# A change to a kernel

A Trainium2 kernel in Tile. Each change is traced through the code before it is run; then its result is given, and at the end why.

## The inputs

From the reference program:

~~~python
D_MODEL = 1024
BATCH = 1
SEQ = 1024
DEPTH = 2
N_MIXERS = 2
HEAD_DIM_A = 64
DIL_GROUPS = ((128, 1), (512, 4), (2048, 16))
HEADS_PER_GROUP_A = 6
N_HEADS_A = HEADS_PER_GROUP_A * len(DIL_GROUPS)
WIDTH_A = N_HEADS_A * HEAD_DIM_A
N_BUCKETS = 32
T5_MAX_DISTANCE = 1024
N_HEADS_B = 16
QK_NOPE_DIM = 64
QK_ROPE_DIM = 32
V_HEAD_DIM = 64
Q_LORA_RANK = 256
KV_LORA_RANK = 128
WIDTH_B = N_HEADS_B * V_HEAD_DIM
IN_B = Q_LORA_RANK + KV_LORA_RANK + QK_ROPE_DIM + WIDTH_B
ROPE_THETA = 10000.0
Q_BLOCK = 128
DEPTH_A = (DEPTH + N_MIXERS - 1) // N_MIXERS
DEPTH_B = DEPTH // N_MIXERS
DEEPNORM_ALPHA = (2.0 * DEPTH) ** 0.25
DEEPNORM_BETA = (8.0 * DEPTH) ** -0.25
LN_EPS = 1e-5
RMS_EPS = 1e-6
NEG_INF = -1e30
DA_HEADS = 4
DA_QK_DIM = 64
DA_V_DIM = 2 * DA_QK_DIM
DA_ROT_DIM = DA_QK_DIM // 4
ROPE_THETA_2 = 500000.0
RET_HEADS = 4
RET_QK_DIM = 32
RET_V_DIM = 2 * RET_QK_DIM
RET_THETA = 10000.0
RET_CHUNK = 128
POOL_GROUPS = 4
POOL_DIM = 64
IN_WIDTH = 2560
D_FF = 2816
def setup_inputs(seed=0):
    out = dict(first_inputs(seed))
    for name, value in second_inputs(seed + 1).items():
        if name != "x":
            out[name + "_2"] = value
    return out
def setup_inputs(seed=0):
    import zlib
    import numpy as np
    out = dict(_drawn_inputs(seed))
    spreads = {}
    factors = {'rel_bias': 8.0, 'ada_b': 8.0, 'b_q_norm': 8.0, 'b_w_uq': 7.866, 'b_kv_norm': 8.0}
    for name, (base, spread) in spreads.items():
        noise = np.random.default_rng([zlib.crc32(name.encode()), seed]).standard_normal(out[name].shape)
        drawn = base * np.exp(spread * noise) if base else spread * noise
        out[name] = __import__('jax').numpy.asarray(drawn.astype(out[name].dtype))
    for name, factor in factors.items():
        out[name] = (out[name] * factor).astype(out[name].dtype)
    return out
~~~

## The kernel

This version passes the check below. Parts that the changes do not touch are left out, as marked.

~~~python
# ... lines 1 to 3 stand in the diff
import concourse.bass as bass
import concourse.bacc as bacc
import concourse.tile as tile
from concourse import bass_utils, mybir
from concourse.masks import make_identity
F32 = mybir.dt.float32
F32R = mybir.dt.float32r
I32 = mybir.dt.int32
AF = mybir.ActivationFunctionType
OP = mybir.AluOpType
AX = mybir.AxisListType
PSUM = bass.MemoryType.PSUM
DRAM = bass.MemoryType.DRAM
P = 128
S = 1024
D = 1024
NT = 8
KT = 8
NEG = -1e30
WA = 1152
DILS = (1, 4, 16)
ALPHA = 4.0 ** 0.25
HB = 16
IN_B = 1440
DFF = 2816
NCT = DFF // P
def host_constants():
# ... lines 31 to 33 left out
    for g, dil in enumerate(DILS):
        for i in range(512):
            off = i - 255
            if abs(off) > 64:
                oh[32, g, i] = 1.0
                continue
            rel = off * dil
# ... lines 41 to 76 left out
    cm = np.where(idx[None, :] <= idx[:, None], 0.0, NEG).astype(f)
# ... lines 78 to 85 left out
class UT:
    def __init__(self, k, name):
        self.hi = [k.ut.tile([P, 4, KT, P], F32R, tag=f"uh{h}", name=f"uh{h}_{name}") for h in range(2)]
        self.lo = [k.ut.tile([P, 4, KT, P], F32R, tag=f"ul{h}", name=f"ul{h}_{name}") for h in range(2)]
    def rhs(self, part, half, kt):
        return (self.hi if part == 0 else self.lo)[half][:, :, kt, :]
    def lhs(self, part, t, kt):
        return (self.hi if part == 0 else self.lo)[t // 4][:, t % 4, kt, :]
class Pools:
    def __init__(self, rest, tags):
        self.rest, self.tags = rest, tags
    def tile(self, shape, dtype, **kw):
        return self.tags.get(kw.get("tag"), self.rest).tile(shape, dtype, **kw)
class TagPool:
    def __init__(self, k, ctx, name, bufs, side):
        self.k, self.ctx, self.name, self.bufs, self.side, self.pools = k, ctx, name, bufs, side, {}
    def reserve(self, *tags):
        for t in tags:
            self.pools[t] = self.k.pool(self.ctx, f"{self.name}_{t}", bufs=self.bufs, side=self.side)
    def tile(self, shape, dtype, **kw):
        t = kw.get("tag") or kw["name"]
        if t.startswith("dconst"):
            return self.pools["dconst"].tile(shape, dtype, **kw)
        if t not in self.pools:
            self.reserve(t)
        return self.pools[t].tile(shape, dtype, **kw)
PASSES = ((1, 0), (0, 0), (0, 1))
class Kern:
    def __init__(self, nc, tc, ins, out):
        self.nc, self.tc, self.i, self.out = nc, tc, ins, out
        self.n = 0
        self.ready = {}
        self.pin = False
        self.ps = Pools(None, {})
    def mm(self, *args, **kw):
        ins = self.nc.tensor.matmul(*args, **kw)
        if self.pin:
            self.tc.keep_in_program_order(ins)
    def tr(self, *args):
        ins = self.nc.tensor.transpose(*args)
        if self.pin:
            self.tc.keep_in_program_order(ins)
    def nm(self, s):
        self.n += 1
        return f"{s}_{self.n}"
    def pool(self, ctx, name, bufs=1, space=None, side="left"):
        kw = {} if space is None else {"space": space}
        if space != DRAM:
            kw["side"] = side
        return ctx.enter_context(self.tc.tile_pool(name=self.nm(name), bufs=bufs, **kw))
    def tags(self, ctx, name, bufs=1, side="left"):
# ... lines 137 to 141 left out
    def pp(self, tag, bufs, shape=None):
        return self.ps.tile(shape or [P, 512], F32, tag=tag, bufs=bufs, name=self.nm(tag))
    def raw(self, shape=None):
        return self.wr.tile(shape or [P, 1024], F32, tag="wr", bufs=5, name=self.nm("wr"))
    def split(self, hi, lo, src, scale=None):
        nc = self.nc
        if scale is None:
            nc.scalar.copy(hi, src)
            nc.vector.tensor_tensor(lo, src, hi.bitcast(F32), OP.subtract)
        else:
            nc.scalar.mul(hi, src, scale)
            nc.vector.scalar_tensor_tensor(lo, src, scale, hi.bitcast(F32), OP.mult, OP.subtract)
    def wsplit(self, hi, lo, raw, eng=None, cut=1):
        self.nc.vector.tensor_copy(hi, raw)
        n = hi.shape[-1] // cut
        for c in range(cut):
            cs = slice(c * n, (c + 1) * n)
            (eng or self.nc.gpsimd).tensor_tensor(lo[..., cs], raw[..., cs], hi[..., cs].bitcast(F32), OP.subtract)
    def bcast_load(self, dst, row):
        self.nc.sync.dma_start(dst, row.partition_broadcast(P))
    def load_w(self, pool, w, c0, n, kts=KT, tag="w", bufs=None, dve=0, cut=1):
        nc = self.nc
        step = min(kts, max(1, 1024 // n))
        res = []
        kw = {} if bufs is None else {"bufs": bufs}
        for k0 in range(0, kts, step):
            m = min(step, kts - k0)
            r = self.raw([P, step, n])
            nc.sync.dma_start(r[:, :m], w[k0 * P:(k0 + m) * P, c0:c0 + n].rearrange("(k p) n -> p k n", p=P))
            hi = pool.tile([P, step, n], F32R, tag=tag + "h", name=self.nm(tag + "h"), **kw)
            lo = pool.tile([P, step, n], F32R, tag=tag + "l", name=self.nm(tag + "l"), **kw)
            eng = nc.vector if dve and (k0 // step) % dve == 0 else nc.gpsimd
            self.wsplit(hi[:, :m], lo[:, :m], r[:, :m], eng, cut)
            res += [(hi[:, j], lo[:, j]) for j in range(m)]
        return res
# ... lines 177 to 188 stand in the diff
        for kt in range(kts):
            for a, b in PASSES:
                self.mm(ps, lhs(b, kt), w[kt][a][:, cols], start=(m == 0), stop=(m == 3 * kts - 1))
                m += 1
    def transposes(self, dst, src, n):
        for k in range(n):
            self.tr(dst[:, k], src[:, k * P:(k + 1) * P], self.ident)
    def to_T(self, src, ut, t):
        for h in range(2):
            ps = self.pp("t", 2, [P, 4, P])
            self.transposes(ps, src[:, h * 512:(h + 1) * 512], 4)
            ks = slice(h * 4, h * 4 + 4)
            self.split(ut.hi[t // 4][:, t % 4, ks], ut.lo[t // 4][:, t % 4, ks], ps)
    def rsqrt(self, y, v, pool, src=None, mul=1.0, eps=0.0):
        nc = self.nc
        t = pool.tile(list(v.shape), F32, tag="rs", bufs=4, name=self.nm("rs"))
        yi = y.bitcast(I32)
        if src is not None:
            nc.vector.tensor_scalar(v, src, mul, eps, OP.mult, OP.add)
        nc.vector.tensor_scalar(yi, v.bitcast(I32), 1, None, OP.arith_shift_right)
        if v.shape[-1] == 1 and len(v.shape) == 2:
            m = pool.tile(list(v.shape), F32, tag="rs2", bufs=4, name=self.nm("rs"))
            nc.vector.tensor_scalar(m, v, -0.5, None, OP.mult)
            nc.vector.tensor_scalar(yi, yi, -1, 0x5F3759DF, OP.mult, OP.add)
            for _ in range(3):
# ... lines 214 to 217 left out
        for _ in range(3):
# ... lines 219 to 221 left out
    def silu2(self, out, src, tmp):
        self.nc.scalar.activation(tmp, src, AF.Tanh, scale=0.5)
        self.nc.vector.scalar_tensor_tensor(out, tmp, 1.0, src, OP.add, OP.mult)
    def rms_rstd(self, src, n, eps, junk, pool):
        nc = self.nc
        ss = pool.tile([P, 1], F32, tag="ss", bufs=4, name=self.nm("ss"))
        nc.scalar.activation(junk, src, AF.Square, accum_out=ss)
# ... lines 229 to 232 left out
    def setup(self, ctx):
        nc = self.nc
        self.cp = self.pool(ctx, "const")
        self.wr = self.pool(ctx, "wraw")
        self.ut = self.pool(ctx, "ut")
        self.dr = self.pool(ctx, "dram", space=DRAM)
        self.ident = self.cp.tile([P, P], F32, name="ident")
        make_identity(nc, self.ident)
        self.xs = [self.dr.tile([S, D], F32, name=f"xs{j}") for j in range(2)]
        self.modd = self.dr.tile([4, 1024], F32, name="modd")
    def transposed_columns(self, dst, rows_ap, nrow, pool):
        nc = self.nc
        t = pool.tile([nrow, P], F32, tag="tc", bufs=2, name=self.nm("tc"))
        nc.sync.dma_start(t, rows_ap)
        ps = self.pp("t", 2)
        self.tr(ps[:, :nrow], t, self.ident[:nrow, :nrow])
        nc.vector.tensor_copy(dst, ps[:, :nrow])
    def phase_A(self, x_in):
        nc, i = self.nc, self.i
        with ExitStack() as ctx:
            self.wp = self.tags(ctx, "wp", bufs=3)
            ut = UT(self, "a")
            cs = self.cp.tile([P, KT], F32, name="cs")
            tvd = self.dr.tile([18, 512], F32, name="tvd")
            tbd = self.dr.tile([18, P, 512], F32, name="tbd")
            with ExitStack() as c0:
                tp = self.tags(c0, "a0", side="right")
                self.psum(c0, "txm")
                c8 = tp.tile([P, KT], F32, name="c8")
# ... lines 262 to 265 left out
                for t in range(NT):
                    xt = tp.tile([P, D], F32, tag="xt", bufs=4, name=self.nm("xt"))
                    nc.scalar.dma_start(xt, x_in[t * P:(t + 1) * P, :])
                    for h in range(2):
                        ps = self.pp("x", 4, [P, 4, P])
                        self.transposes(ps, xt[:, h * 512:(h + 1) * 512], 4)
                        dst = xT[:, h * 4:h * 4 + 4, t * P:(t + 1) * P]
                        if h:
                            nc.scalar.copy(dst, ps)
                        else:
                            nc.vector.tensor_copy(dst, ps)
# ... lines 277 to 281 left out
                cz = tp.tile([P, KT + 1, 256], F32, name="cz")
                nc.gpsimd.memset(cz, 0.0)
                for kt in range(KT + 1):
                    nc.gpsimd.tensor_copy(cz[:, kt, ::17], (cs[:, kt:kt + 1] if kt < KT else self.ones).to_broadcast([P, 16]))
                acc = tp.tile([P, 2, 1024], F32, name="acc")
                mp = self.pp("m", 1, [16, P])
                self.ready[0] = self.load_w(self.wp, i["a_w_in"][0], 0, P)
                def add_rows(j, kt, src, start=False, stop=False):
                    for q in range(8):
                        c = j * 8 + q
                        self.mm(mp, cz[:, kt, c * 16:c * 16 + 16], src[:, q * P:(q + 1) * P],
                                         start=start and c == 0, stop=stop and c == 15)
                KD = 6
                for kt in range(KT):
                    for j in range(2):
# ... lines 297 to 300 left out
                        elif kt == 0:
                            nc.vector.tensor_scalar(acc[:, j], r, cs[:, 0:1], None, OP.mult)
                        else:
                            nc.vector.scalar_tensor_tensor(acc[:, j], r, cs[:, kt:kt + 1], acc[:, j], OP.mult, OP.add)
                for j in range(2):
                    add_rows(j, KT, acc[:, j], stop=True)
                row = tp.tile([16, P], F32, name="row")
                nc.vector.tensor_copy(row, mp)
                mt = self.pp("t", 2)
                self.tr(mt[:, :16], row, self.ident[:16, :16])
                nc.vector.tensor_tensor(mc, mc, mt[:, :16], OP.add)
                for kt in range(KT):
                    xm = tp.tile([P, S], F32, tag="xt", bufs=4, name=self.nm("xm"))
                    nc.vector.tensor_scalar(xm, xT[:, kt], mc[:, 8 + kt:9 + kt], mc[:, kt:kt + 1], OP.mult, OP.add)
                    for h in range(2):
                        hs = slice(h * 512, (h + 1) * 512)
                        nc.scalar.activation(ut.hi[h][:, :, kt], xT[:, kt, hs], AF.Identity,
                                             bias=mc[:, kt:kt + 1], scale=mc[:, 8 + kt:9 + kt])
                        eng = nc.gpsimd if h and kt % 2 else nc.vector
                        eng.tensor_tensor(ut.lo[h][:, :, kt], xm[:, hs].rearrange("p (t n) -> p t n", n=P),
                                          ut.hi[h][:, :, kt].bitcast(F32), OP.subtract)
# ... lines 322 to 324 left out
                nc.vector.memset(rb[32:33, :], NEG)
                nc.scalar.dma_start(rb[:32, :], i["rel_bias"])
                tvs = []
                for g in range(3):
                    ps = self.pp("x", 4)
                    self.mm(ps[:6, :], rb[:, g * 6:(g + 1) * 6], oh[:, g, :], start=True, stop=True)
                    tvs.append(tp.tile([6, 512], F32, tag="tv", bufs=3, name=self.nm("tv")))
                    nc.vector.tensor_copy(tvs[g], ps[:6, :])
                for g in range(3):
                    nc.sync.dma_start(tvd[g * 6:(g + 1) * 6, :], tvs[g])
                    nc.sync.dma_start(tbd[g * 6:(g + 1) * 6],
                                      tvd[g * 6:(g + 1) * 6, None, :].to_broadcast([6, P, 512]))
            self.psum(ctx, "tg")
            c1 = ExitStack()
            self.psum(c1, "", "so")
            ag = self.tags(ctx, "ag")
            lp = Pools(self.tags(c1, "al", side="right"), {t: ag for t in ("sg", "wb", "xs", "o")})
            yT = self.dr.tile([WA, S], F32, name="yTa")
            std = self.dr.tile([3, S, 12], F32, name="std")
            wtd = self.dr.tile([3, 3, 2, S], F32, name="wtd")
# ... lines 345 to 391 stand in the diff
            r = self.raw()
            nc.sync.dma_start(r, i["ada_w"][layer, kt * P:(kt + 1) * P, part * 1024:(part + 1) * 1024])
            if kt == 0:
# ... lines 395 to 400 stand in the diff
            qs = slice(q * 512, (q + 1) * 512)
            ps = self.pp("t", 2)
            self.mm(ps[:1], self.ones, acc[:, qs], start=True, stop=True)
            if part == 1:
                nc.vector.scalar_tensor_tensor(ab[:, qs], ps[:1], 1.0, ab[:, qs], OP.add, OP.add)
            else:
# ... lines 407 to 413 stand in the diff
        def perm(ap):
            return ap.rearrange("p (i d) -> p d i", d=dil)
        def flat(ap):
# ... lines 417 to 496 stand in the diff
                                                   OP.mult, OP.add)
                else:
# ... lines 499 to 550 stand in the diff
        nc.sync.dma_start(st, std[hp].rearrange("(t p) (a g s) -> p t a g s", p=P, a=2, g=3))
        mn = lp.tile([P, NT, 2], F32, tag="st1", bufs=1, name=self.nm("st1"))
        e = lp.tile([P, NT, 2, 3], F32, tag="st2", bufs=1, name=self.nm("st2"))
        z = lp.tile([P, NT, 2, 3], F32, tag="st3", bufs=1, name=self.nm("st3"))
        zz = lp.tile([P, NT, 2], F32, tag="st4", bufs=1, name=self.nm("st4"))
        nc.vector.tensor_reduce(mn, st[:, :, :, :, 0], AX.X, OP.min)
        for g in range(3):
            nc.vector.tensor_tensor(e[:, :, :, g], mn, st[:, :, :, g, 0], OP.subtract)
        nc.scalar.activation(e, e, AF.Exp)
        for g in range(3):
            nc.vector.tensor_tensor(z[:, :, :, g], e[:, :, :, g], st[:, :, :, g, 1], OP.mult)
        nc.vector.tensor_reduce(zz, z, AX.X, OP.add)
        nc.vector.reciprocal(zz, zz)
        for g in range(3):
            nc.vector.tensor_tensor(z[:, :, :, g], e[:, :, :, g], zz, OP.mult)
        for g in range(3):
            for a in range(2):
                nc.sync.dma_start(wtd[hp, g, a, :].rearrange("(t p) -> p t", p=P), z[:, :, a, g])
    def rope_pairs(self, eng, a, b, cos, sin, pool, shp):
# ... lines 570 to 576 left out
    def phase_B(self, ut):
        nc, i = self.nc, self.i
        w_in = i["b_w_in"][0]
        sgd = self.dr.tile([1024, S], F32, name="sgd")
        yT = self.dr.tile([1024, S], F32, name="yTb")
        rd = self.dr.tile([HB, S], F32, name="rdb")
        with ExitStack() as ctx:
            kp = self.tags(ctx, "bk")
            cr = ExitStack()
            rp = self.tags(cr, "bl", side="right")
            lat = [rp.tile([P, 3, S], F32R, name=self.nm("lat")) for _ in range(2)]
            kbuf = [[kp.tile([96, S], F32R, name=self.nm("kb")) for _ in range(2)] for _ in range(4)]
            rope = kp.tile([P, NT, 2, 16], F32, name="rope32")
            nc.sync.dma_start(rope, i["k_rope32"])
            with ExitStack() as c1:
                gp = self.tags(c1, "b1g", bufs=2)
                c0 = ExitStack()
                lp = self.tags(c0, "b1", side="right")
                self.psum(c1, "tn", "g")
# ... lines 596 to 598 left out
                w = self.load_w(lp, w_in, 0, 416, tag="wb", bufs=4)
                for t in range(NT):
                    ps = self.pp("n", 2)
                    self.gemm_N(ps[:, :416], w, slice(0, 416), lambda b, kt: ut.lhs(b, t, kt))
# ... lines 603 to 606 left out
                    for j, (a, n) in enumerate(((0, 256), (256, 128))):
                        nc.scalar.activation(junk[:, :n], ps[:, a:a + n], AF.Square, accum_out=ss[:, j:j + 1])
                        nc.vector.tensor_scalar(ss[:, j:j + 1], ss[:, j:j + 1], 1.0 / n, 1e-6, OP.mult, OP.add)
                    self.rsqrt(rr, ss, lp)
                    for j, (a, n) in enumerate(((0, 256), (256, 128))):
                        nc.vector.scalar_tensor_tensor(c[:, a:a + n], ps[:, a:a + n], rr[:, j:j + 1], gq[:, a:a + n],
                                                       OP.mult, OP.mult)
                    nc.scalar.copy(c[:, 384:416], ps[:, 384:416])
# ... lines 615 to 618 left out
                    self.tr(tp[:32, 3, :], c[:, 384:416], self.ident)
                    ts = slice(t * P, (t + 1) * P)
                    self.split(lat[0][:, :, ts], lat[1][:, :, ts], tp[:, :3])
                    self.split(kbuf[0][0][64:96, ts], kbuf[0][1][64:96, ts], tp[:32, 3])
                c0.close()
                for j in range(8):
                    ps = [self.pp("g", 4) for _ in range(2)]
                    self.gemm_T(self.load_w(gp, w_in, 416 + j * P, P), ut, ps)
                    sg = gp.tile([P, S], F32, tag="sg", bufs=1, name=self.nm("sg"))
                    for h in range(2):
                        th = gp.tile([P, 512], F32, tag="th", bufs=2, name=self.nm("th"))
# ... lines 630 to 635 left out
            parts = [(list(range(a, b)), yb[a:b]) for a, b in ((0, 4), (4, 6), (6, 7), (7, 8))]
            ct = ExitStack()
# ... lines 638 to 640 left out
            with ExitStack() as c2:
                tail = self.mla_heads(c2, cr, lat, kbuf, rope, sgd, yT, rd, begin_tail)
        return self.tail_finish(ct, tail, parts[1:], i["b_w_out"][0], self.xs[0], 1)
    def mla_heads(self, ctx, cr, lat, kbuf, rope, sgd, yT, rd, begin_tail):
        nc, i = self.nc, self.i
        lp = self.tags(ctx, "b2")
# ... lines 647 to 651 left out
        def quad_w(qd):
# ... lines 653 to 659 left out
            vt = self.ut.tile([P, NT, 4, P], F32R, tag=("uh1", "ul1")[qd % 2], name=self.nm("v"))
            quad[qd] = (qr, wv, vt, wq)
        def quad_q(qd, t, ps):
            qr, _, _, wq = quad[qd]
# ... lines 664 to 668 left out
        def quad_v(qd, t, ps):
            _, wv, vt, _ = quad[qd]
# ... lines 671 to 674 left out
        def pair_k(qd, pr, half):
            wv = quad[qd][1]
            hs = slice(half * 512, (half + 1) * 512)
# ... lines 678 to 680 left out
            for a in range(2):
                kb = kbuf[pr * 2 + a]
                self.split(kb[0][0:64, hs], kb[1][0:64, hs], ps[a * 64:(a + 1) * 64])
        def pair_o(j):
            sg = lp.tile([P, S], F32, tag="sgb", bufs=1, name=self.nm("sg"))
            nc.sync.dma_start(sg, sgd[j * P:(j + 1) * P, :])
            pair[j] = (sg, lp.tile([P, S], F32, tag="ob", bufs=2, name=self.nm("o")))
        def head_qT(head, h):
            if h == 0:
                head_q[head] = [lp.tile([96, NT, P], F32R, tag=n, bufs=2, name=self.nm(n)) for n in ("qh", "ql")]
            qh, ql = head_q[head]
# ... lines 692 to 696 left out
        def scores(n):
            head, t = divmod(n, NT)
            if t == 0:
                stats[head] = lp.tile([P, NT], F32, tag="smb", bufs=2, name=self.nm("sm"))
            qh, ql = head_q[head]
            kh, kl = kbuf[head % 4]
            sp = self.pp("s", 2, [P, 1024])
            for half in range(2):
                hs = slice(half * 512, (half + 1) * 512)
                for m, (x, y) in enumerate(((ql, kh), (qh, kh), (qh, kl))):
                    self.mm(sp[:, hs], x[:, t, :], y[:, hs], start=(m == 0), stop=(m == 2))
            nm = lp.tile([P, 1], F32, tag="nmb", bufs=4, name=self.nm("nm"))
            nc.vector.tensor_reduce(nm, sp, AX.X, OP.max, negate=True)
            pe = lp.tile([P, S], F32, tag="pe", bufs=2, name=self.nm("pe"))
            nc.scalar.activation(pe, sp, AF.Exp, bias=nm, accum_out=stats[head][:, t:t + 1])
            probs[n] = pe
        def transpose(n):
            qp = n // 2
            if n % 2 == 0:
                outs[qp] = self.ut.tile([P, 2, KT, 256], F32R, tag=("uh0", "ul0")[qp % 2], name=self.nm("pt"))
            pt, pe = outs[qp], probs.pop(n)
            qs = slice(n % 2 * P, (n % 2 + 1) * P)
            for h in range(2):
                tp = self.pp("t", 2, [P, 4, P])
                self.transposes(tp, pe[:, h * 512:(h + 1) * 512], 4)
                ks = slice(h * 4, h * 4 + 4)
                self.split(pt[:, 0, ks, qs], pt[:, 1, ks, qs], tp)
        def values(qp, part):
            head = qp // 4
            hq, a = head % 4, head % 2
            pt, vt, o = outs[qp], quad[head // 4][2], pair[head // 2][1]
# ... lines 728 to 742 left out
        def finish(head):
            sm = stats.pop(head)
            nc.vector.tensor_scalar(sm, sm, 2.0, None, OP.mult)
            nc.vector.reciprocal(sm, sm)
            nc.sync.dma_start(rd[head].rearrange("(t p) -> p t", p=P), sm)
            if head % 2:
                j = head // 2
                sg, o = pair.pop(j)
                rb = self.raw()
                for b in range(2):
                    nc.sync.dma_start(rb[b * 64:(b + 1) * 64, :], rd[j * 2 + b].partition_broadcast(64))
                nc.gpsimd.tensor_tensor(sg, sg, rb, OP.mult)
                nc.gpsimd.tensor_tensor(o, o, sg, OP.mult)
                nc.sync.dma_start(yT[j * P:(j + 1) * P, :], o)
# ... lines 757 to 764 left out
        self.pin = True
        for n in range(NQ + 4):
            head, t = divmod(n, NT)
# ... lines 768 to 773 left out
            more = head + 2 < HB and qd * 4 + 4 < HB
# ... lines 775 to 794 left out
            if n == NQ - NT - 1:
                tail = begin_tail()
        self.pin = False
# ... lines 798 to 801 left out
        for n, kt in enumerate(kts):
# ... lines 803 to 808 left out
    def tail_begin(self, ctx, parts, w_out, layer, eng):
        pool = self.tags(ctx, "fe", side="right")
        if layer == 0:
            self.psum(ctx, "", "y")
        gate = self.raw()
        self.bcast_load(gate, self.modd[0] if layer == 0 else self.modd[3])
        w = self.tail_weights(pool, w_out, [k for ks, _ in parts for k in ks], gate, eng)
        return pool, gate, w, parts
    def tail_finish(self, ctx, early, late, w_out, x_res, layer):
        nc, i = self.nc, self.i
        ut = UT(self, f"n{layer}")
# ... lines 820 to 895 left out
        w_in = i["w_in_2"][l]
# ... lines 897 to 921 left out
                yy = self.wr.tile([P, 2, 4, P], F32R, tag="wr", bufs=5, name=self.nm("wr"))
# ... lines 923 to 971 left out
        qk = lp.tile([P, NT, 256], F32, name="rqk")
        sg = lp.tile([P, NT, 256], F32, name="rsg")
# ... lines 974 to 1001 left out
        for half in range(2):
# ... lines 1003 to 1067 left out
        rs = lp.tile([P, NT, 4], F32, name=self.nm("rrs"))
# ... lines 1069 to 1077 left out
    def diff_attention(self, dp, wn, l, ut, w_in, mixd, late_pool, begin_tail, more_tail):
# ... lines 1079 to 1099 left out
        vs = []
# ... lines 1101 to 1108 left out
        lp = late_pool()
# ... lines 1110 to 1121 left out
        def project(n):
            h, t = divmod(n, NT)
            ps = self.pp("g", 2)[:, :256]
            self.gemm_N(ps, wq[h], slice(0, 256), lambda b, kt: ut.lhs(b, t, kt))
            c = dp.tile([P, 6, 64], F32, tag="dc", bufs=3, name=self.nm("dc"))
            nc.scalar.mul(c[:, 0:2].rearrange("p a b -> p (a b)"), ps[:, :P], 0.125)
            nc.scalar.copy(c[:, 2:].rearrange("p (a e) b -> p a e b", a=2),
                           ps[:, P:].rearrange("p (a b) -> p a b", a=2)[:, :, None, :].to_broadcast([P, 2, 2, 64]))
            self.rope_pairs(nc.gpsimd, c[:, :, 0:8], c[:, :, 8:16],
                            rope[:, t, 0, None, :].to_broadcast([P, 6, 8]),
                            rope[:, t, 1, None, :].to_broadcast([P, 6, 8]), dp, [P, 6, 8])
            raw_qk[n] = c
# ... lines 1134 to 1152 left out
        def scores(n, m):
            h, t = divmod(n, NT)
            W = (t + 1) * P
# ... lines 1156 to 1179 left out
        def transpose(n, half):
            t = n % NT
            if half * 4 > t:
                return
            m = min(4, t + 1 - half * 4)
            hi, lo = (lp.tile([P, 4, P], F32R, tag=f"dp{x}{half}", bufs=1, name=self.nm("dp")) for x in "hl")
            tp = self.pp("t", 2, [P, 4, P])
            self.transposes(tp, ex[n][0][0][:, half * 512:], m)
            self.split(hi[:, :m], lo[:, :m], tp[:, :m])
            pt.setdefault(n, []).extend((hi[:, j], lo[:, j]) for j in range(m))
# ... lines 1190 to 1208 left out
        def finish(n):
            h, t = divmod(n, NT)
            if n >= 0 and t % 4 == 3:
                oa, ss = oas.pop(n // 4)
                rr = lp.tile([P, 4], F32, tag="drr", bufs=2, name=self.nm("drr"))
                nc.vector.tensor_scalar(ss, ss, 1.0 / P, 1e-6, OP.mult, OP.add)
                self.rsqrt(rr, ss, lp)
                for j in range(4):
                    nc.vector.scalar_tensor_tensor(oa[:, j], oa[:, j], rr[:, j:j + 1], gs, OP.mult, OP.mult)
                nc.sync.dma_start(mixd[(t - 3) * P:(t + 1) * P, h * P:(h + 1) * P].rearrange("(t p) n -> p t n", p=P), oa)
        NQ = 4 * NT
        load_qk(0)
        self.pin = True
# ... lines 1222 to 1244 left out
        self.pin = False
# ... lines 1246 to 1260 left out
        ut = UT(self, f"m{l}")
        w_early, _, raws, ys = early
# ... lines 1263 to 1325 left out
    def phase_mlp(self, l, ut, x_res, last):
        nc, i = self.nc, self.i
        G = 2
# ... lines 1329 to 1421 left out
        ut, xd = k.phase_A(ins["x"][0])
# ... lines 1423 to 1425 left out
        ut, xd = k.phase_B(ut)
# ... lines 1427 to 1445 left out
    res = bass_utils.run_bass_kernel_spmd(nc, [arrays], core_ids=[0])
    return np.asarray(res.results[0]["out"]).reshape(1, S, D)
~~~

## The check

Each version is built for the chip and then run in the instruction-level simulator with its race detector on. The run must end, and the outputs must be finite and agree with the reference within bounds. A version can fail by a data race, a semaphore race, a deadlock, NaN or inf, wrong values, a read of memory that it has not written, or a refusal by the build. The simulator fills memory that was never written with NaN and refuses most reads of bytes that still belong to an earlier tile. Tile gives a tile its slot at its first write; tiles of one tag take their slots in the order in which the code first writes them, while other ready work may be reordered; a deadlock over slots is found when the kernel is built.

## Change 1, to the kernel above

~~~diff
--- before.py
+++ after.py
@@ -1,3 +1,4 @@
+import itertools
 import math
 from contextlib import ExitStack, contextmanager
 import numpy as np
@@ -177,12 +178,13 @@
     def gemm_T(self, w, ut, out, cols=slice(0, P)):
         nc = self.nc
         for half in range(2):
-            n = 0
-            for kt in range(KT):
-                for a, b in PASSES:
-                    self.mm(out[half], w[kt][a][:, cols], ut.rhs(b, half, kt),
-                                     start=(n == 0), stop=(n == 3 * KT - 1))
-                    n += 1
+            self.gemm_T_half(w, ut, half, out[half], cols)
+    def gemm_T_half(self, w, ut, half, ps, cols=slice(0, P)):
+        n = 0
+        for kt in range(KT):
+            for a, b in PASSES:
+                self.mm(ps, w[kt][a][:, cols], ut.rhs(b, half, kt), start=(n == 0), stop=(n == 3 * KT - 1))
+                n += 1
     def gemm_N(self, ps, w, cols, lhs, kts=KT):
         nc = self.nc
         m = 0
@@ -345,47 +347,89 @@
             parts = [([3 * g + hp for g in range(3)], yT.rearrange("(g h p) n -> h g p n", g=3, p=P)[hp])
                      for hp in range(3)]
             w_in = i["a_w_in"][0]
-            mod_jobs = [(0, 2), (1, 0), (1, 1), (1, 2)]
-            for hp in range(3):
-                os = []
-                for g in range(3):
-                    os.append(self.dil_group(lp, ut, w_in, hp, g, tbd, std))
-                    if mod_jobs:
-                        self.mod_job(lp, cs, *mod_jobs.pop(0))
-                self.dil_weights(lp, hp, std, wtd)
-                if hp == 1:
-                    self.load_conv(lp)
-                gws = [self.load_w(self.wp, w_in, 3 * WA + g * 384 + hp * P, P) for g in range(3)]
-                if hp == 2:
-                    c1.close()
-                    ct = ExitStack()
-                    tail = self.tail_begin(ct, parts[:2], i["a_w_out"][0], 0, nc.vector)
-                for g in range(3):
-                    c0 = g * 384 + hp * P
-                    ps = [self.pp("g", 2) for _ in range(2)]
-                    self.gemm_T(gws[g], ut, ps)
-                    sg = lp.tile([P, S], F32, tag="sg", bufs=2, name=self.nm("sg"))
-                    for h in range(2):
-                        hs = slice(h * 512, (h + 1) * 512)
-                        th = lp.tile([P, 512], F32, tag="xs", bufs=3, name=self.nm("th"))
-                        self.silu2(sg[:, hs], ps[h], th)
-                    wb = lp.tile([P, S], F32, tag="wb", bufs=1, name=self.nm("wb"))
-                    for a in range(2):
-                        nc.sync.dma_start(wb[a * 64:(a + 1) * 64, :], wtd[hp, g, a, :].partition_broadcast(64))
-                    nc.vector.tensor_tensor(sg, sg, wb, OP.mult)
-                    nc.gpsimd.tensor_tensor(sg, sg, os[g], OP.mult)
-                    nc.sync.dma_start(yT[c0:c0 + P, :], sg)
+            groups = [(hp, g) for hp in range(3) for g in range(3)]
+            qkv = {}
+            fills = {j: self.dil_project(lp, ut, w_in, *groups[j], qkv) for j in range(9)}
+            for _ in fills[0]:
+                pass
+            mods = {0: (0, 2), 1: (1, 0), 2: (1, 1), 4: (1, 2)}
+            conv = self.load_conv(lp)
+            self.pin = True
+            os, pend = {}, []
+            def step(job):
+                if job:
+                    job.scores()
+                if pend:
+                    pend[0].transpose()
+                yield
+                if pend:
+                    pend.pop().values()
+                if job:
+                    pend.append(job)
+            for j, (hp, g) in enumerate(groups):
+                jobs = self.dil_batches(lp, hp, g, tbd, std, qkv[j], os)
+                more = [fills[j + 1]] if j < 8 else []
+                if hp and g == 0:
+                    more = [self.dil_gate(lp, ut, w_in, hp - 1, gg, os, wtd, yT) for gg in range(3)] + more
+                if j == 3:
+                    more.append(conv)
+                steps = {0: 7, 1: 7, 2: 7, 3: 21, 6: 13}.get(j, 7 if j < 8 else 0)
+                more = itertools.chain(*more)
+                done = 0
+                acc = self.mod_sum(lp, cs, *mods[j]) if j in mods else None
+                for m, job in enumerate(jobs):
+                    if m == 0 and hp and g == 0:
+                        for _ in step(job):
+                            pass
+                        self.dil_weights(lp, hp - 1, std, wtd)
+                        continue
+                    for _ in step(job):
+                        while done * len(jobs) < steps * (m + 1):
+                            next(more, None)
+                            done += 1
+                for _ in more:
+                    pass
+                if acc is not None:
+                    self.mod_row(lp, acc, *mods[j])
+            for _ in step(None):
+                pass
+            self.dil_weights(lp, 2, std, wtd)
+            self.pin = False
+            c1.close()
+            ct = ExitStack()
+            tail = self.tail_begin(ct, parts[:2], i["a_w_out"][0], 0, nc.vector)
+            for g in range(3):
+                for _ in self.dil_gate(lp, ut, w_in, 2, g, os, wtd, yT):
+                    pass
         return self.tail_finish(ct, tail, parts[2:], i["a_w_out"][0], x_in, 0)
+    def dil_gate(self, lp, ut, w_in, hp, g, os, wtd, yT):
+        nc = self.nc
+        c0 = g * 384 + hp * P
+        w = self.load_w(self.wp, w_in, 3 * WA + c0, P)
+        ps = [self.pp("g", 2) for _ in range(2)]
+        sg = lp.tile([P, S], F32, tag="sg", bufs=2, name=self.nm("sg"))
+        for h in range(2):
+            self.gemm_T_half(w, ut, h, ps[h])
+            th = lp.tile([P, 512], F32, tag="xs", bufs=3, name=self.nm("th"))
+            self.silu2(sg[:, h * 512:(h + 1) * 512], ps[h], th)
+            yield
+        wb = lp.tile([P, S], F32, tag="wb", bufs=1, name=self.nm("wb"))
+        for a in range(2):
+            nc.sync.dma_start(wb[a * 64:(a + 1) * 64, :], wtd[hp, g, a, :].partition_broadcast(64))
+        nc.vector.tensor_tensor(sg, sg, wb, OP.mult)
+        nc.gpsimd.tensor_tensor(sg, sg, os[hp, g], OP.mult)
+        nc.sync.dma_start(yT[c0:c0 + P, :], sg)
     def load_conv(self, lp):
         i = self.i
         self.cw = []
         for l in range(2):
             cw = self.cp.tile([P, 4, 2 * NCT], F32, name=f"cw{l}")
-            for j in range(3):
-                self.transposed_columns(cw[:, j], i["conv_w_2"][l, j].rearrange("(c p) -> c p", p=P), 2 * NCT, lp)
-            self.transposed_columns(cw[:, 3], i["conv_b_2"][l].rearrange("(c p) -> c p", p=P), 2 * NCT, lp)
             self.cw.append(cw)
-    def mod_job(self, lp, cs, layer, part):
+            for j in range(4):
+                row = i["conv_w_2"][l, j] if j < 3 else i["conv_b_2"][l]
+                self.transposed_columns(cw[:, j], row.rearrange("(c p) -> c p", p=P), 2 * NCT, lp)
+                yield
+    def mod_sum(self, lp, cs, layer, part):
         nc, i = self.nc, self.i
         acc = lp.tile([P, 1024], F32, tag="wb", bufs=1, name=self.nm("macc"))
         for kt in range(KT):
@@ -395,6 +439,9 @@
                 nc.vector.tensor_scalar(acc, r, cs[:, 0:1], None, OP.mult)
             else:
                 nc.vector.scalar_tensor_tensor(acc, r, cs[:, kt:kt + 1], acc, OP.mult, OP.add)
+        return acc
+    def mod_row(self, lp, acc, layer, part):
+        nc, i = self.nc, self.i
         ab = lp.tile([1, 1024], F32, tag="sg", bufs=2, name=self.nm("mab"))
         nc.sync.dma_start(ab, i["ada_b"][layer, None, part * 1024:(part + 1) * 1024])
         for q in range(2):
@@ -407,7 +454,7 @@
                 nc.vector.tensor_tensor(ab[:, qs], ps[:1], ab[:, qs], OP.add)
         slot = {(0, 2): 0, (1, 0): 1, (1, 1): 2, (1, 2): 3}[(layer, part)]
         nc.sync.dma_start(self.modd[slot, None, :], ab)
-    def dil_group(self, lp, ut, w_in, hp, g, tbd, std):
+    def dil_project(self, lp, ut, w_in, hp, g, res):
         nc = self.nc
         dil = DILS[g]
         c0 = g * 384 + hp * P
@@ -417,80 +464,117 @@
             return ap.rearrange("p (d i) -> p d i", d=dil)
         hl = S // dil // 2
         halves = [slice(0, hl), slice(hl, 2 * hl)]
-        def project(wc):
+        out = res[hp * 3 + g] = []
+        def project(wc, evac):
             w = self.ready.pop(wc + c0, None) or self.load_w(self.wp, w_in, wc + c0, P)
-            ps = [self.pp("g", 2) for _ in range(2)]
-            self.gemm_T(w, ut, ps)
-            return ps
-        qk = []
+            for h in range(2):
+                ps = self.pp("g", 2)
+                self.gemm_T_half(w, ut, h, ps)
+                evac(h, perm(ps))
+                yield
         for nme, wc in (("q", 0), ("k", WA)):
-            ps = project(wc)
             if g == 2:
                 t = lp.tile([P, S], F32, tag=nme + "h", bufs=2, name=self.nm(nme + "f"))
-                for h in range(2):
-                    if nme == "q":
-                        nc.scalar.copy(flat(t)[:, :, halves[h]], perm(ps[h]))
-                    else:
-                        nc.vector.tensor_copy(flat(t)[:, :, halves[h]], perm(ps[h]))
-                qk.append((t, None))
+                out.append((t, None))
+                copy = nc.scalar.copy if nme == "q" else nc.vector.tensor_copy
+                yield from project(wc, lambda h, ps: copy(flat(t)[:, :, halves[h]], ps))
             else:
                 hi = lp.tile([P, S], F32R, tag=nme + "h", bufs=2, name=self.nm(nme + "h"))
                 lo = lp.tile([P, S], F32R, tag=nme + "l", bufs=2, name=self.nm(nme + "l"))
-                for h in range(2):
-                    self.split(flat(hi)[:, :, halves[h]], flat(lo)[:, :, halves[h]], perm(ps[h]))
-                qk.append((hi, lo))
-        ps = project(2 * WA)
+                out.append((hi, lo))
+                yield from project(wc, lambda h, ps: self.split(flat(hi)[:, :, halves[h]], flat(lo)[:, :, halves[h]], ps))
         vt = lp.tile([P, S], F32, tag="vt", bufs=1, name=self.nm("vt"))
-        for h in range(2):
-            nc.scalar.copy(flat(vt)[:, :, halves[h]], perm(ps[h]))
+        yield from project(2 * WA, lambda h, ps: nc.scalar.copy(flat(vt)[:, :, halves[h]], ps))
         vh = lp.tile([P, NT, P], F32R, tag="vh", bufs=2, name=self.nm("vh"))
         vl = lp.tile([P, NT, P], F32R, tag="vl", bufs=2, name=self.nm("vl"))
+        out.append((vh, vl))
         for h in range(2):
             tp = self.pp("t", 2, [P, 4, P])
             self.transposes(tp, vt[:, h * 512:(h + 1) * 512], 4)
             self.split(vh[:, h * 4:h * 4 + 4], vl[:, h * 4:h * 4 + 4], tp)
-        (qh, ql), (kh, kl) = qk
-        o = lp.tile([P, S], F32, tag="o", bufs=3, name=self.nm("o"))
-        for a in range(2):
-            head = g * 6 + hp * 2 + a
-            r0 = a * 64
-            T = lp.tile([P, 384], F32, tag="T", bufs=2, name=self.nm("T"))
-            src = tbd[head]
-            nc.sync.dma_start(T, bass.AP(src.tensor, src.offset + 127, [[511, P], [1, 384]]))
-            if g == 2:
-                nc.vector.memset(T[0:64, 192:256], NEG)
-                nc.vector.memset(T[64:128, 128:192], NEG)
-            bat = []
-            if g == 0:
-                bat.append((64, 128, [(0, 0, 64), (960, 896, 0)], [T[0:64, 128:256], T[0:64, 64:192]]))
-                for j0 in (1, 3, 5, 7):
-                    js = [j for j in (j0, j0 + 1) if j < 8]
-                    bat.append((128, 256, [(128 * j - 64, 128 * j - 128, 128 * j) for j in js], [T[:, 64:320]]))
-            elif g == 1:
-                for qt in range(2):
-                    bs = T[:, 128:384] if qt == 0 else T[:, 0:256]
-                    for ph in (0, 2):
-                        bat.append((128, 256, [(p * 256 + qt * P, p * 256, p * 256 + qt * P)
-                                               for p in (ph, ph + 1)], [bs]))
-            else:
-                for j0 in (0, 4):
-                    bat.append((128, 128, [(j * P, j * P, j * P) for j in range(j0, j0 + 4)], [T[:, 128:256]]))
-            nmx = lp.tile([P, 9], F32, tag="nmx", bufs=2, name=self.nm("nmx"))
-            sm = lp.tile([P, 9], F32, tag="sm", bufs=2, name=self.nm("sm"))
-            ops = self.pp("o", 1, [P, 1024])
-            col = 0
-            for rows, wd, tl, bias in bat:
+        yield
+    def dil_batches(self, lp, hp, g, tbd, std, qkv, os):
+        nc = self.nc
+        dil = DILS[g]
+        kern = self
+        def perm(ap):
+            return ap.rearrange("p (i d) -> p d i", d=dil)
+        def flat(ap):
+            return ap.rearrange("p (d i) -> p d i", d=dil)
+        o = os[hp, g] = lp.tile([P, S], F32, tag="o", bufs=3, name=self.nm("o"))
+        class Head:
+            def __init__(self, a):
+                self.a, self.r0 = a, a * 64
+                T = lp.tile([P, 384], F32, tag="T", bufs=2, name=kern.nm("T"))
+                src = tbd[g * 6 + hp * 2 + a]
+                nc.sync.dma_start(T, bass.AP(src.tensor, src.offset + 127, [[511, P], [1, 384]]))
+                if g == 2:
+                    nc.vector.memset(T[0:64, 192:256], NEG)
+                    nc.vector.memset(T[64:128, 128:192], NEG)
+                bat = []
+                if g == 0:
+                    bat.append((64, 128, [(0, 0, 64), (960, 896, 0)], [T[0:64, 128:256], T[0:64, 64:192]]))
+                    for j0 in (1, 3, 5, 7):
+                        js = [j for j in (j0, j0 + 1) if j < 8]
+                        bat.append((128, 256, [(128 * j - 64, 128 * j - 128, 128 * j) for j in js], [T[:, 64:320]]))
+                elif g == 1:
+                    for qt in range(2):
+                        bs = T[:, 128:384] if qt == 0 else T[:, 0:256]
+                        for ph in (0, 2):
+                            bat.append((128, 256, [(p * 256 + qt * P, p * 256, p * 256 + qt * P)
+                                                   for p in (ph, ph + 1)], [bs]))
+                else:
+                    for j0 in (0, 4):
+                        bat.append((128, 128, [(j * P, j * P, j * P) for j in range(j0, j0 + 4)], [T[:, 128:256]]))
+                self.nmx = lp.tile([P, 9], F32, tag="nmx", bufs=2, name=kern.nm("nmx"))
+                self.sm = lp.tile([P, 9], F32, tag="sm", bufs=2, name=kern.nm("sm"))
+                self.ops = None
+                col = 0
+                self.jobs = []
+                for n, b in enumerate(bat):
+                    self.jobs.append(Job(self, col, n == len(bat) - 1, *b))
+                    col += len(b[2])
+            def finish(self):
+                ops, a, nmx, sm = self.ops, self.a, self.nmx, self.sm
+                orow = o[self.r0:self.r0 + 64, :]
+                if g == 0:
+                    nc.scalar.mul(orow[:, 0:960], ops[:64, 64:1024], 0.5)
+                    nc.vector.tensor_scalar(orow[:, 960:1024], ops[:64, 0:64], 0.5, None, OP.mult)
+                else:
+                    nc.scalar.mul(perm(orow), flat(ops[:64, :]), 0.5)
+                for sidx, tl_ in ((0, nmx), (1, sm)):
+                    c = a * 6 + g * 2 + sidx
+                    dst = std[hp]
+                    if g == 0:
+                        nc.sync.dma_start(dst[0:64, c:c + 1], tl_[:64, 0:1])
+                        nc.sync.dma_start(dst[960:1024, c:c + 1], tl_[:64, 1:2])
+                        nc.sync.dma_start(dst[64:960, c].rearrange("(t p) -> p t", p=P), tl_[:, 2:9])
+                    elif g == 1:
+                        for qt in range(2):
+                            nc.sync.dma_start(dst[qt * 512:(qt + 1) * 512, c].rearrange("(p h) -> p h", h=4),
+                                              tl_[:, qt * 4:qt * 4 + 4])
+                    else:
+                        v = dst[:, c].rearrange("(p j e) -> e p j", e=2, j=8)
+                        for e in range(2):
+                            nc.sync.dma_start(v[e], tl_[e * 64:(e + 1) * 64, 0:8])
+        class Job:
+            def __init__(self, head, col, last, rows, wd, tl, bias):
+                self.head, self.col, self.last, self.rows, self.wd, self.tl, self.bias = head, col, last, rows, wd, tl, bias
+                self.nblk = wd // P
+            def scores(self):
+                rows, wd, tl, bias, col, hd = self.rows, self.wd, self.tl, self.bias, self.col, self.head
+                (qh, ql), (kh, kl) = qkv[:2]
+                rs = slice(hd.r0, hd.r0 + 64)
                 nb = len(tl)
-                sp = self.pp("s", 2, [P, 512 // wd, wd])
+                sp = kern.pp("s", 2, [P, 512 // wd, wd])
                 for j, (q0, k0, _) in enumerate(tl):
                     if g == 2:
-                        self.mm(sp[:rows, j, :], qh[r0:r0 + 64, q0:q0 + rows], kh[r0:r0 + 64, k0:k0 + wd],
-                                         start=True, stop=True)
+                        kern.mm(sp[:rows, j, :], qh[rs, q0:q0 + rows], kh[rs, k0:k0 + wd], start=True, stop=True)
                     else:
                         for n, (x, y) in enumerate(((ql, kh), (qh, kh), (qh, kl))):
-                            self.mm(sp[:rows, j, :], x[r0:r0 + 64, q0:q0 + rows],
-                                             y[r0:r0 + 64, k0:k0 + wd], start=(n == 0), stop=(n == 2))
-                xs = lp.tile([P, 512 // wd, wd], F32, tag="xs", bufs=3, name=self.nm("xs"))
+                            kern.mm(sp[:rows, j, :], x[rs, q0:q0 + rows], y[rs, k0:k0 + wd],
+                                    start=(n == 0), stop=(n == 2))
+                xs = self.xs = lp.tile([P, 512 // wd, wd], F32, tag="xs", bufs=3, name=kern.nm("xs"))
                 if len(bias) == 1:
                     nc.vector.scalar_tensor_tensor(xs[:rows, :nb], sp[:rows, :nb], 0.125,
                                                    bias[0][:, None, :].to_broadcast([rows, nb, wd]),
@@ -499,52 +583,38 @@
                     for j in range(nb):
                         nc.vector.scalar_tensor_tensor(xs[:rows, j], sp[:rows, j], 0.125, bias[j],
                                                        OP.mult, OP.add)
-                nc.vector.tensor_reduce(nmx[:rows, col:col + nb], xs[:rows, :nb], AX.X, OP.max, negate=True)
+                nc.vector.tensor_reduce(hd.nmx[:rows, col:col + nb], xs[:rows, :nb], AX.X, OP.max, negate=True)
                 for j in range(nb):
-                    nc.scalar.activation(xs[:rows, j], xs[:rows, j], AF.Exp, bias=nmx[:rows, col + j:col + j + 1],
-                                         accum_out=sm[:rows, col + j:col + j + 1])
-                nblk = wd // P
-                tpz = self.pp("t", 2, [P, 4, P])
+                    nc.scalar.activation(xs[:rows, j], xs[:rows, j], AF.Exp, bias=hd.nmx[:rows, col + j:col + j + 1],
+                                         accum_out=hd.sm[:rows, col + j:col + j + 1])
+            def transpose(self):
+                rows, nb, nblk = self.rows, len(self.tl), self.nblk
+                tp = kern.pp("t", 2, [P, 4, P])
                 for j in range(nb):
                     for b in range(nblk):
-                        self.tr(tpz[:, j * nblk + b, :rows], xs[:rows, j, b * P:(b + 1) * P],
-                                            self.ident[:rows, :rows])
-                pth = lp.tile([P, 4, P], F32R, tag="pth", bufs=2, name=self.nm("pth"))
-                ptl = lp.tile([P, 4, P], F32R, tag="ptl", bufs=2, name=self.nm("ptl"))
+                        kern.tr(tp[:, j * nblk + b, :rows], self.xs[:rows, j, b * P:(b + 1) * P],
+                                kern.ident[:rows, :rows])
+                self.ph = lp.tile([P, 4, P], F32R, tag="pth", bufs=2, name=kern.nm("pth"))
+                self.pl = lp.tile([P, 4, P], F32R, tag="ptl", bufs=2, name=kern.nm("ptl"))
                 m = nb * nblk
-                self.split(pth[:, :m, :rows], ptl[:, :m, :rows], tpz[:, :m, :rows])
-                for j, (q0, k0, op) in enumerate(tl):
+                kern.split(self.ph[:, :m, :rows], self.pl[:, :m, :rows], tp[:, :m, :rows])
+            def values(self):
+                hd, rows, nblk = self.head, self.rows, self.nblk
+                vh, vl = qkv[2]
+                if hd.ops is None:
+                    hd.ops = kern.pp("o", 1, [P, 1024])
+                vs = slice(hd.r0, hd.r0 + 64)
+                for j, (q0, k0, op) in enumerate(self.tl):
                     n = 0
                     for b in range(nblk):
                         kb = k0 // P + b
-                        vs = slice(r0, r0 + 64)
-                        for x, y in ((vl, pth), (vh, pth), (vh, ptl)):
-                            self.mm(ops[:64, op:op + rows], x[:, kb, vs], y[:, j * nblk + b, :rows],
-                                             start=(n == 0), stop=(n == 3 * nblk - 1))
+                        for x, y in ((vl, self.ph), (vh, self.ph), (vh, self.pl)):
+                            kern.mm(hd.ops[:64, op:op + rows], x[:, kb, vs], y[:, j * nblk + b, :rows],
+                                    start=(n == 0), stop=(n == 3 * nblk - 1))
                             n += 1
-                col += nb
-            orow = o[r0:r0 + 64, :]
-            if g == 0:
-                nc.scalar.mul(orow[:, 0:960], ops[:64, 64:1024], 0.5)
-                nc.vector.tensor_scalar(orow[:, 960:1024], ops[:64, 0:64], 0.5, None, OP.mult)
-            else:
-                nc.scalar.mul(perm(orow), flat(ops[:64, :]), 0.5)
-            for sidx, tl_ in ((0, nmx), (1, sm)):
-                c = a * 6 + g * 2 + sidx
-                dst = std[hp]
-                if g == 0:
-                    nc.sync.dma_start(dst[0:64, c:c + 1], tl_[:64, 0:1])
-                    nc.sync.dma_start(dst[960:1024, c:c + 1], tl_[:64, 1:2])
-                    nc.sync.dma_start(dst[64:960, c].rearrange("(t p) -> p t", p=P), tl_[:, 2:9])
-                elif g == 1:
-                    for qt in range(2):
-                        nc.sync.dma_start(dst[qt * 512:(qt + 1) * 512, c].rearrange("(p h) -> p h", h=4),
-                                          tl_[:, qt * 4:qt * 4 + 4])
-                else:
-                    v = dst[:, c].rearrange("(p j e) -> e p j", e=2, j=8)
-                    for e in range(2):
-                        nc.sync.dma_start(v[e], tl_[e * 64:(e + 1) * 64, 0:8])
-        return o
+                if self.last:
+                    hd.finish()
+        return [job for a in range(2) for job in Head(a).jobs]
     def dil_weights(self, lp, hp, std, wtd):
         nc = self.nc
         st = lp.tile([P, NT, 2, 3, 2], F32, tag="st", bufs=1, name=self.nm("st"))
~~~

### Trace

1. Hunks in order.
 - `import itertools` is added.
 - `gemm_T` delegates to the new `gemm_T_half`, one PSUM tile per call.
 - The main loop of `phase_A` becomes a software pipeline over nine groups. It touches tags `qh/ql/kh/kl/vt/vh/vl`, `xs`, `sg`, `wb`, `o`, `T`, `nmx`, `sm`, and PSUM tags `t`, `g`, `s`, `o`. The tensor queue is pinned.
 - `dil_gate` is a generator: weights, two halves, then the `wtd` multiply and the store to `yT`.
 - `load_conv` is a generator with 8 yields.
 - `mod_job` splits into `mod_sum` and `mod_row`.
 - `dil_group` splits into `dil_project` (generator) and `dil_batches` (`Head`, `Job`).

2. `gemm_T_half`. For kt=0..7 and three passes, n runs 0..23, `start` at 0 and `stop` at `3 * KT - 1` = 23. One output of 512 fp32 is one bank, so its start flag clears only that bank's bits. No other group is open in that bank. The arithmetic is as before.

3. Are the generators drained before their results are read? `fills[0]` is run out before the loop. Later, `for _ in more: pass` at the end of group j empties `fills[j + 1]`, and only then does j+1 call `dil_batches(..., qkv[j], os)`. `out = res[hp * 3 + g] = []` runs at the first `next`, so the key exists by then. Yields per fill: 2 for q, 2 for k, 2 for v and 1 final, 7 in all, which is what `steps` says. For j=3: three gates × 2 + 7 + 8 conv = 21. For j=6: 6 + 7 = 13. The lambdas read `t`, `hi`, `lo` and `copy` late, but `yield from` finishes inside the same iteration, so the names still mean the right tiles. `self.ready[0]` is popped by `wc + c0` = 0 in `fills[0]`.

4. New names in the classes. `Head.__init__` uses `Job`, a local bound before `Head(a)` is called in the return line. `finish` reads the enclosing `o`, `perm`, `flat`, `g`, `hp`; each call of `dil_batches` has its own copies, so the previous group's last job still uses its own. `hd.ops` is set in `values` before `finish` is reached. Names resolve.

5. Job order. In `step(job)`: scores(m), transpose(m-1), yield with fills, values(m-1), append. At most one job is pending. For j=0, m=0 only scores and a fill run. For m=1: scores(1), transpose(0), fills, values(0). At the first job of j+1 the old group's last values and `finish` run. The final `step(None)` drains job 3 of group 8. Every job gets its three stages.

6. Slots of q, k, v (2 each). Could a fill overwrite data still in use? `qh` for j+1 takes the slot of j-1, whose last scores came before any of group j. `vh` of j-1 is read by values at m=0 of group j, after that step's fills. The tightest group has 4 jobs, j=2: m=0 makes `done*4 < 7`, two calls, both q halves; m=1 brings 4, m=2 brings 6, m=3 brings 7. `vh` is written only in the seventh, at m=3, after the old values. So neither an overwrite nor a wait on later tensor work arises. `vt` has one slot and is consumed in the same generator.

7. Tag `o` in SBUF, three slots. os(0,0..2) are all live when group 3 starts. o(1,0) is first written by `finish` of head 0: job 4 (g=0 has 5 jobs per head), run in step m=5. At m=0 nothing is filled. At m=1, `done*10 < 42` gives 5 calls; at m=2, `< 63` gives 7. Gate 0's reader `nc.gpsimd.tensor_tensor(sg, sg, os[g...])` is emitted in call 3, gate 2's in call 7. All come before m=5. For j=6: m=1 gives 3 calls, m=3 gives 6, m=4 gives 7, again before m=5. The slot can be freed without waiting for later pinned matmuls.

8. Do the gates have their weights? At j=3, m=0 the loop drives `step(job)` to the end, so group 2's last `finish` has issued its `std` stores. Then `self.dil_weights(lp, hp - 1, std, wtd)` runs and only from m=1 do gates read `wtd`. Tile orders conflicting accesses to a DRAM tile. Both heads of all three groups are present, so `st` is fully written.

9. Tag `xs`, three slots, shared by job scores and gate `th`, with the tensor queue pinned: a slot cycle? In j=3, m=1: xs(1) is held until transpose(1), which is pinned after this step's gate matmuls. First writes: xs(1), th1..th5, then xs(2). xs(0) is released by transpose(0), already ahead of the gates. So two slots circulate among th1..th5, each released by `silu2`'s second instruction, which needs only its own `ps` and a `sg` slot. With slots taken from a free pool, th3 takes th1's slot rather than xs(1)'s. Under strict rotation th3 would wait for xs(1) and close a cycle. Tile allocates from the free pool, so this stays open-ended but works. xs(2) then gets one of the two circulating slots, and transpose(1) follows scores(2).

10. `sg` (2 slots): gate 2 waits for gate 0's store to `yT`, which needs `wb`, os and the DMA, none behind later tensor work. `wb` (1 slot): macc of j=0, 1, 2 is read by `mod_row` at each group's end, before the gates of j=3; macc of j=4 comes after those gates and ends before j=6. The `mod_sum` of j=1 and of j=2 waits for the slot on an earlier pinned matmul only. `ab` from `sg` is stored at once.

11. `T`, `nmx`, `sm` (2 slots). Both heads' `T` are loaded at the start of the group. The old ones are last read in scores, all issued. New `nmx` of head 0 takes old head 0's slot, while old head 1's is still needed by its `finish` at m=0; new head 1 writes at m=5 (m=2 for g=2). No conflict. `pth/ptl` hold one pending job plus the next.

12. PSUM: `t` 2, `g` 2, `s` 2, `o` 2 banks, eight as before. `ops` of head 1 is first written after head 0's `finish` is emitted; its readers wait on nothing later. Each value group opens and closes inside one `values`, so no second start flag falls between a group's matmuls in one bank. The Trainium skill's PSUM page says a start clears the bits, not the data, of the bank; finished columns keep their sums.

13. The end. `c1.close()` comes after the last `finish` and `dil_weights`. The later gates use `sg`, `wb`, `xs`, `o` from `ag` through `Pools`, and PSUM `g` on `ctx`; none sits in `c1`, and all those tags exist already. Their `load_w` now takes `wr` slots after `tail_begin`; `gate` keeps one of five. The body of `tail_weights` is left out; phase B likewise calls `self.raw()` in `finish` after `begin_tail`, so raw slots remain usable there. `modd[0]` was stored at the end of j=0.

14. Conv: `self.cw.append(cw)` precedes the columns, and all 8 yields are drained by the end of j=3, with `tc` in `c1` still open. Instruction kinds and operand partitions match the removed code; tags and buffer counts add no space.

15. Weighing: no certain fault found. The riskiest new access is `xs` shared between a held probability tile and gate temporaries under the pin; allocation from free slots and `silu2`'s prompt release close it. The next is o(1,0), closed by the fill counts of step 7. The forecast is a pass, with a slot deadlock the remaining risk.

Verdict before the run: it passes the check (chance of passing: 83 in 100).

### Result

The version passed the check.

## Why change 1 passed

A near version deadlocked:

~~~text
DeadlockException: Deadlock detected!
Tile tc_489_2880 (needed by I-2881, InstDMACopy from kernel.py::248) is waiting for a slot of tag 'tc' of pool 'al_tc_479' (bufs=2); all of that tag's slots are held by tc_478_2842, tc_481_2847.
Tile T_515_2995 (needed by I-2996, InstDMACopy from kernel.py::507) is waiting for a slot of tag 'T' of pool 'al_T_119' (bufs=2); all of that tag's slots are held by T_366_2146, T_369_2150.
Tile wb_394_2264 (needed by I-2265, InstDMACopy from kernel.py::415) is waiting for a slot of tag 'wb' of pool 'ag_wb_128' (bufs=1); all of that tag's slots are held by macc_372_2154.
[cut]
~~~

From that version to this one:

~~~diff
--- before.py
+++ after.py
@@ -353,5 +353,5 @@
             for _ in fills[0]:
                 pass
-            mods = [(0, 2), (1, 0), (1, 1), (1, 2)]
+            mods = {0: (0, 2), 1: (1, 0), 2: (1, 1), 4: (1, 2)}
             conv = self.load_conv(lp)
             self.pin = True
@@ -377,12 +377,15 @@
                 more = itertools.chain(*more)
                 done = 0
-                acc = self.mod_sum(lp, cs, *mods[j]) if j < len(mods) else None
+                acc = self.mod_sum(lp, cs, *mods[j]) if j in mods else None
                 for m, job in enumerate(jobs):
+                    if m == 0 and hp and g == 0:
+                        for _ in step(job):
+                            pass
+                        self.dil_weights(lp, hp - 1, std, wtd)
+                        continue
                     for _ in step(job):
                         while done * len(jobs) < steps * (m + 1):
                             next(more, None)
                             done += 1
-                    if m == 0 and hp and g == 0:
-                        self.dil_weights(lp, hp - 1, std, wtd)
                 for _ in more:
                     pass
~~~

The easiest place to break was `wb`, one slot shared by the `mod_sum` accumulator and each gate's `wtd` broadcast. `mods = {0: (0, 2), 1: (1, 0), 2: (1, 1), 4: (1, 2)}` leaves group 3 without an accumulator, so gates and accumulators never hold it in one group.

The near version ran `mod_sum` for every j below 4. Its message names the pair: `wb_394_2264` waits while `macc_372_2154` holds the slot. Only j = 3 has both gates and an accumulator there. The accumulator's last reader is `mod_row`'s matmul, issued after the gates under `self.pin = True`. Likely chain: gates 0 and 1 keep both `sg` slots, gate 2's `silu2` gets none, its two `g` tiles stay full, and the next pinned projection and hence `mod_row` never issue. The `T` and `tc` waits likely follow from the stalled tensor queue. Rule, from the code and message: a one-slot tile must not wait for a reader pinned behind the waiter's own successors.

The new `m == 0` branch closes another hole, not run: there the near version made 3 fill calls at j = 3, and the third issues gate 0's `wtd` read before `dil_weights`.

On a chip. No chip run of this version is shown, and a pass in the simulator leaves that open.

The trace in hindsight. The forecast was right. Step 10 decided it: macc of j = 0, 1, 2 ends before the gates of j = 3, and j = 4's comes after them. Step 8 closed the `wtd` order.

Step 11 is false for g = 1: "new head 1 writes at m=5 (m=2 for g=2)". With 4 jobs per head, g = 1 writes at m=4; its conclusion stands.

Step 9 called `xs` the open risk, resting on the free-pool allocator; the pass settles that this build finds no slot cycle there. Step 13 rested on the left-out `tail_weights`; the pass settles that for this version. The fill counts of steps 3, 6 and 7 recount correctly.

To carry over. When work is interleaved under a pinned tensor order, list for each one-slot tag every tile live in the same group, and check that the holder's last reader is not pinned behind work that must wait for the slot.
